# A change to a kernel

A Trainium2 kernel in raw Bass. Each change is traced through the code before it is run; then its result is given, and at the end why.

## The inputs

From the reference program:

~~~python
D_MODEL = 1024
BATCH = 1
SEQ = 256
DEPTH = 2
DEC_BATCH = 8
DEC_SEQ = 4
PAST_LEN = 1024
PAGE_SIZE = 128
N_MIXERS = 2
N_RET_LAYERS = (DEPTH + 1) // 2
N_MOBA_LAYERS = DEPTH // 2
RET_HEADS = 4
RET_DK = 256
RET_DV = 512
RET_CHUNK = 128
RET_QK = RET_HEADS * RET_DK
RET_V = RET_HEADS * RET_DV
MOBA_HEADS = 8
MOBA_DH = 128
MOBA_W = MOBA_HEADS * MOBA_DH
MOBA_BLOCK = 256
MOBA_TOPK = 3
MOBA_QBLK = 16
EPS = 1e-6
NEG = -1e30
kernel_name = "retnet_moba_hybrid_step"
_drawn_inputs = setup_inputs
def setup_inputs(seed: int = 0) -> dict:
    key = jax.random.key(seed)
    ks = jax.random.split(key, 20)
    n_pages = PAST_LEN // PAGE_SIZE
    used = DEC_BATCH * n_pages
    n_pool = used + max(1, used // 4)
    f32 = jnp.float32
    D = D_MODEL
    nrm = lambda k, shape, s: jax.random.normal(k, shape, f32) * s
    page_table = jax.random.permutation(ks[0], n_pool)[:used].reshape(DEC_BATCH, n_pages).astype(jnp.int32)
    return {
        "x_prompt": nrm(ks[1], (BATCH, SEQ, D), 1.0),
        "x_sample": nrm(ks[2], (DEC_BATCH, DEC_SEQ, D), 1.0),
        "c_prompt": nrm(ks[3], (BATCH, D), 1.0),
        "c_sample": nrm(ks[4], (DEC_BATCH, D), 1.0),
        "state_ret": nrm(ks[5], (N_RET_LAYERS, DEC_BATCH, RET_HEADS, RET_DK, RET_DV), 0.1),
        "cache_k": nrm(ks[6], (N_MOBA_LAYERS, n_pool, PAGE_SIZE, MOBA_HEADS, MOBA_DH), 1.0),
        "cache_v": nrm(ks[7], (N_MOBA_LAYERS, n_pool, PAGE_SIZE, MOBA_HEADS, MOBA_DH), 1.0),
        "page_table": page_table,
        "norm_g": 1.0 + nrm(ks[8], (DEPTH, D), 0.02),
        "w_ada": nrm(ks[9], (DEPTH, D, 3 * D), 0.5 * D ** -0.5),
        "b_ada": nrm(ks[10], (DEPTH, 3 * D), 0.02),
        "w_ret_in": nrm(ks[11], (N_RET_LAYERS, D, 2 * RET_QK + 2 * RET_V), D ** -0.5),
        "ret_gn_g": 1.0 + nrm(ks[12], (N_RET_LAYERS, RET_HEADS, RET_DV), 0.02),
        "w_ret_out": nrm(ks[13], (N_RET_LAYERS, RET_V, D), RET_V ** -0.5),
        "w_moba_in": nrm(ks[14], (N_MOBA_LAYERS, D, 4 * MOBA_W), D ** -0.5),
        "moba_q_g": 1.0 + nrm(ks[15], (N_MOBA_LAYERS, MOBA_DH), 0.02),
        "moba_k_g": 1.0 + nrm(ks[16], (N_MOBA_LAYERS, MOBA_DH), 0.02),
        "w_moba_out": nrm(ks[17], (N_MOBA_LAYERS, MOBA_W, D), MOBA_W ** -0.5),
    }
def setup_inputs(seed=0):
    import zlib
    import numpy as np
    out = dict(_drawn_inputs(seed))
    spreads = {}
    factors = {}
    for name, (base, spread) in spreads.items():
        noise = np.random.default_rng([zlib.crc32(name.encode()), seed]).standard_normal(out[name].shape)
        drawn = base * np.exp(spread * noise) if base else spread * noise
        out[name] = __import__('jax').numpy.asarray(drawn.astype(out[name].dtype))
    for name, factor in factors.items():
        out[name] = (out[name] * factor).astype(out[name].dtype)
    return out
~~~

## The kernel

This version passes the check below. Parts that the changes do not touch are left out, as marked.

~~~python
from contextlib import ExitStack
import numpy as np
import concourse.bass as bass
from concourse import mybir
F32 = mybir.dt.float32
F32R = mybir.dt.float32r
I32 = mybir.dt.int32
ALU = mybir.AluOpType
ACT = mybir.ActivationFunctionType
AX_X = mybir.AxisListType.X
P = 128
D = 1024
KT = D // P
CH = 512
NP = 256
NS = 8
TS = 4
ROWS = NP + NS * TS
RH, DK, DV = 4, 256, 512
MH, DH = 8, 128
# ... lines 21 to 24 left out
RING = 4
ADA_FIRST, ADA_GATE = (2, 3, 0, 1), (4, 5)
# ... lines 27 to 31 left out
    at, out = 0, {}
# ... lines 33 to 36 left out
def const_table():
# ... lines 38 to 41 left out
        at, n = where[name]
# ... lines 43 to 49 left out
    gamma = 1.0 - 2.0 ** (-5.0 - np.arange(RH))
# ... lines 51 to 72 left out
    put("alibi", -slope[:, None] * (PAST + q[:, None] - kpos[None, :] - 32 * ii[:, None]))
    s, key = np.arange(NS), np.arange(32)
    ok = ((ii[:, None, None] == 0) & (key[None, None, :] // TS == s[None, :, None])
# ... lines 76 to 89 stand in the diff
            units += [("ada", 1, c) for c in ADA_GATE]
    for s in range(NS):
        units += [("k", s, 0), ("k", s, 1), ("v", s, 0), ("v", s, 1)]
# ... lines 93 to 96 left out
def bank_plan():
    plan, count, turn = {}, [0] * 8, {"pair": 0, "misc": 0}
    def use(label, bank):
        plan[label] = (bank, count[bank])
        count[bank] += 1
    def misc(label):
        use(label, 6 + turn["misc"] % 2)
        turn["misc"] += 1
    def pair(a, b):
        k = 2 * (turn["pair"] % 2)
        turn["pair"] += 1
        use(a, k)
        use(b, k + 1)
    def project(tag):
        use(("part",) + tag, 4)
        pair(("row",) + tag + (0,), ("row",) + tag + (1,))
        use(("row",) + tag + (2,), 5)
    def ada(layer, chunks):
        for c in chunks:
            use(("part", "ada", layer, c), 4)
            pair(("mod", layer, c, 0), ("mod", layer, c, 1))
    def turn_h(layer):
        for n in range(3):
            misc(("hT", layer, n, 0))
            misc(("hT", layer, n, 1))
    misc(("cT", 0))
# ... lines 123 to 130 stand in the diff
                misc(("yT", h - 1, n))
        for n in range(3):
            misc(("qkT", h, n))
        project(("ret", h, 2))
        for layer, c in ADA_AT.get(h, ()):
            ada(layer, (c,))
        misc(("scores", h))
        misc(("S1", h, 0))
# ... lines 139 to 153 stand in the diff
        project(("moba", c))
        if c == 1:
            ada(1, ADA_GATE)
# ... lines 157 to 183 left out
def build(nc, t):
    units = stream_units()
    unit_at = {u: n for n, u in enumerate(units)}
# ... lines 187 to 189 left out
    for n, (kind, a, b) in enumerate(units):
        pieces = 4 if kind in ("state", "k", "v") else 2 if kind == "ret" and b == 0 else 1
        total[n % RING] += 16 * pieces
        landed_at.append(total[n % RING])
    with ExitStack() as ctx:
        def sem(name):
# ... lines 196 to 205 stand in the diff
        cT = sb("c_turned", [P, KT, 32])
        part = sb("partial", [P, CH])
        stat = sb("stats", [P, 96])
        ptab = sb("pages", [1, NS * PAGES], I32)
# ... lines 210 to 217 stand in the diff
        arena = sb("arena", [P, size])
        def place(spec):
            at, out = 0, {}
            for name, shape in spec:
                n = int(np.prod(shape))
                v = arena[:, at:at + n]
                if len(shape) == 2:
                    v = v.rearrange("p (a b) -> p a b", a=shape[0])
                if len(shape) == 3:
                    v = v.rearrange("p (a b c) -> p a b c", a=shape[0], b=shape[1])
# ... lines 228 to 240 stand in the diff
        row_qk = L1["kt"].rearrange("p a b -> p (a b)")[:, 0:6 * D].rearrange(
            "p (w n c) -> p w n c", w=2, n=3)
        squares = arena[:, end1 - 9 * P:end1 - 9 * P + CH]
# ... lines 244 to 246 left out
        py = [L1["py"], norm_b[:, 512:768].rearrange("p (a b) -> p a b", a=2)]
# ... lines 248 to 252 left out
        bank = [ctx.enter_context(nc.psum_tensor(f"bank{b}", [P, CH], F32)) for b in range(8)]
        def const(name, pattern=None, **kw):
            at, n = cols[name]
# ... lines 256 to 261 left out
        DEN, RDEN, PICK, LOW, TOPT, TIE, PEN, BMAX, MAXB, BIAS, SUMS, DENS = 48, 49, 50, 52, 53, 54, 58, 62, 66, 68, 74, 80
        def st(at, n=1):
# ... lines 264 to 270 left out
        bias_in = sem("bias_in")
        norm_in = [sem(f"norm_in{i}") for i in range(2)]
        k_parts, v_parts = sem("k_parts"), sem("v_parts")
        psum_zeroed, pool_zeroed, c_silu = sem("psum_zeroed"), sem("pool_zeroed"), sem("c_silu")
        sumsq, root, dve_step, h_ready = sem("sumsq"), sem("root"), sem("dve_step"), sem("h_ready")
        kM_ready, silu_ready, gate_ready, sT_ready = (
            sem(n) for n in ("kM_ready", "silu_ready", "gate_ready", "sT_ready"))
        state_new = sem("state_new")
        state_out = [sem(f"state_out{i}") for i in range(2 * RH)]
# ... lines 280 to 285 stand in the diff
            sem(n) for n in ("bias_ready", "P_ready", "px_ready", "pP_ready", "pr_ready", "py_ready"))
        prompt_state_out, k_out, rows_out = sem("prompt_state_out"), sem("k_out"), sem("rows_out")
        def wait_full(eng, label):
            b, n = plan[label]
            eng.wait_ge(full[b], n + 1)
            return bank[b]
        def wait_read(eng, label):
            b, n = plan[label]
            eng.wait_ge(free[b], n + 1)
        def wait_unit(eng, u):
            n = unit_at[u]
            eng.wait_ge(landed[n % RING], landed_at[n])
            return ring[:, n % RING, :]
        def sealed(ins, label):
            ins.then_inc(full[plan[label][0]], 1)
        def read_out(ins, label):
            ins.then_inc(free[plan[label][0]], 1)
# ... lines 303 to 308 stand in the diff
            def released(n):
                kind, a, b = units[n]
                if kind == "ada":
                    wait_full(sp, ("part", "ada", a, b))
                elif kind == "ret":
                    wait_full(sp, ("row", "ret", a, b, 1))
                elif kind == "rout" and b == 0:
                    sp.wait_ge(half_used, a + 1)
# ... lines 317 to 322 stand in the diff
                elif kind == "v":
                    wait_full(sp, ("PV", a))
            xs = t["x_sample"].rearrange("b s d -> (b s) d")
            sp.wait_ge(pool_zeroed, 2)
            sp.dma_start(c_rows[0:1, :], t["c_prompt"]).then_inc(c_in, 16)
            sp.dma_start(c_rows[1:1 + NS, :], t["c_sample"]).then_inc(c_in, 16)
            sp.dma_start(consts[:, :], t["consts"]).then_inc(consts_in, 16)
            sp.dma_start(bias_ada[0:12, :], t["b_ada"].rearrange("l (c n) -> (l c) n", c=6)).then_inc(bias_in, 16)
            page = None
            for n, (kind, a, b) in enumerate(units):
# ... lines 333 to 339 left out
                slot, got = ring[:, n % RING, :], landed[n % RING]
# ... lines 341 to 381 left out
        def _(pe):
            opened = [0] * 8
            def open_bank(label):
                b, n = plan[label]
                assert opened[b] == n, label
                opened[b] += 1
                if n:
                    pe.wait_ge(free[b], n)
                return bank[b]
            def add_groups(tag):
                label = ("row",) + tag + (2,)
                o = open_bank(label)
                wait_read(pe, ("part",) + tag)
                sealed(pe.matmul(o[:, :], const("rep"), part[:, :], start=True, stop=True), label)
            def project(tag, xT, tiles):
                outs, halves = {}, len(tiles)
                for half in range(halves):
                    w = wait_unit(pe, tiles[half]).rearrange("p (k n) -> p k n", k=KT)
                    ends = half == halves - 1
                    for n in (2, 0, 1):
                        label = ("part",) + tag if n == 2 else ("row",) + tag + (n,)
                        if half == 0:
                            outs[n] = open_bank(label)
                        o = outs[n]
                        for k in range(KT):
                            kk = half * KT + k
                            if n == 2:
                                g = 32 * (k % 4)
                                last = pe.matmul(o[g:g + 32, :], xT[:, kk, NP:ROWS], w[:, k, :],
                                                 start=kk < 4, stop=ends and k >= 4)
                            else:
                                last = pe.matmul(o[:, :], xT[:, kk, n * P:(n + 1) * P], w[:, k, :],
                                                 start=kk == 0, stop=ends and k == KT - 1)
                        if ends:
                            sealed(last, label)
# ... lines 417 to 422 stand in the diff
                    w = wait_unit(pe, ("ada", layer, c)).rearrange("p (k n) -> p k n", k=KT)
                    o = open_bank(label)
                    one = 6 * layer + c
                    pe.matmul(o[0:32, :], ident[:, one:one + 1].broadcast_to([P, 32]), bias_ada[:, :],
                              start=True, stop=False)
                    for k in range(KT):
                        g = 32 * (k % 4)
                        last = pe.matmul(o[g:g + 32, :], cT[:, k, :], w[:, k, :], start=0 < k < 4, stop=k >= 4)
                    sealed(last, label)
                    for n, pick in ((0, "pick_prompt"), (1, "pick_seq")):
                        o = open_bank(("mod", layer, c, n))
                        wait_read(pe, label)
                        sealed(pe.matmul(o[:, :], const(pick), part[:, :], start=True, stop=True),
                               ("mod", layer, c, n))
            def turn(label, srcs):
                o = open_bank(label)
                for i, src in enumerate(srcs):
                    last = pe.transpose(o[:, i * P:(i + 1) * P], src, ident)
                sealed(last, label)
            def turn_h(layer):
                for n in range(3):
                    pe.wait_ge(h_ready, 3 * layer + n + 1)
                    for half in range(2):
                        turn(("hT", layer, n, half),
                             [h_rows[:, n, (4 * half + k) * P:(4 * half + k + 1) * P] for k in range(4)])
                for n in range(3):
                    for half in range(2):
                        wait_read(pe, ("hT", layer, n, half))
# ... lines 451 to 459 left out
            for half in range(2):
                wait_read(pe, ("cT", half))
            pe.wait_ge(bias_in, 16)
# ... lines 463 to 477 stand in the diff
                for n in range(3):
                    wait_read(pe, ("qkT", h, n))
                    m = P if n < 2 else 32
                    for j in range(2):
                        last = pe.matmul(o[:, n * P:n * P + m], qkT[:, n, 2 + j, :], qkT[:, n, j, 0:m],
                                         start=j == 0, stop=j == 1, skip_group_check=True)
                sealed(last, ("scores", h))
                for n in range(3):
                    wait_read(pe, ("row", "ret", h, 1, n))
# ... lines 487 to 493 left out
                for s in range(NS):
                    wait_unit(pe, ("state", h, s // 4))
                    old = state_slot(h, s)
                    for j in range(2):
                        n = 2 * s + j
                        g = 32 * (n % 4)
                        last = pe.matmul(o[g:g + 32, :], L0["qpad"][:, j, 32 * s:32 * s + 32], old[:, j, :],
# ... lines 501 to 505 left out
                pe.matmul(o[:, :], L0["sT"][:, 1, :], v[:, 1, :], start=True, stop=False)
                for j in range(2):
# ... lines 508 to 533 stand in the diff
                pe.wait_ge(qk_rows, 6 * (which + 1))
                for n in range(2):
# ... lines 536 to 538 left out
            for which in range(2):
                for n in range(2):
                    for half in range(2):
                        wait_read(pe, ("pT", which, n, half))
# ... lines 543 to 545 left out
            kt = L1["kt"].rearrange("p (h j) n -> p h j n", h=MH)
            pts = L1["PTs"].rearrange("p w (g i m) -> p w g i m", g=4, i=4)
            pe.wait_ge(new_k_ready, 1)
            def sample_scores(s):
# ... lines 550 to 553 left out
                for e in range(2):
                    for j in range(4):
                        for g in range(4):
                            last = pe.matmul(o[32 * g:32 * g + 32, 0:288], qs[:, g, j, e, :], kt[:, 2 * g + e, j, :],
# ... lines 558 to 594 left out
            for s in range(NS + 2):
# ... lines 596 to 602 left out
                    wait_read(pe, ("PV", s - 1))
                    turn(("OT", s - 1), [L1["oc"]])
# ... lines 605 to 610 stand in the diff
                        wait_read(pe, ("row", "moba", 6 + half, 2))
                        turn(("GT", half), [L1["G"][:, 2, (4 * half + j) * P:(4 * half + j + 1) * P]
# ... lines 613 to 621 left out
        def _(act):
            readers = []
            def copy_part(tag):
                o = wait_full(act, ("part",) + tag)
                if readers:
                    wait_full(act, readers[-1])
                read_out(nc.scalar.activation(part[:, :], o[:, :], ACT.Copy), ("part",) + tag)
                readers.append(("mod", tag[1], tag[2], 1) if tag[0] == "ada" else ("row",) + tag + (2,))
            def norm_rows(layer):
# ... lines 631 to 637 left out
                act.wait_ge(sumsq, 3 * layer + 3)
                nc.scalar.activation(st(ROOT, 3), st(SUMSQ, 3), ACT.Sqrt, bias=const("eps"),
                                     scale=1.0 / D).then_inc(root, 1)
            def turned(dst, label, n):
                o = wait_full(act, label)
# ... lines 643 to 659 stand in the diff
                for n in range(3):
                    label = ("row", "ret", h, 0, n)
# ... lines 662 to 666 left out
                                             scale=const("kdec_p")[:, h:h + 1])
                    else:
# ... lines 669 to 675 stand in the diff
                copy_part(("ret", h, 2))
                for n in range(3):
# ... lines 678 to 684 left out
                if h:
                    act.wait_ge(prompt_state_out, 16 * h)
                for j in range(2):
# ... lines 688 to 693 stand in the diff
                                         bias=const("eps")).then_inc(sd_ready, 1)
# ... lines 695 to 706 stand in the diff
                    if c < 4:
                        o = wait_full(act, label)
# ... lines 709 to 722 left out
            for s in range(NS + 2):
# ... lines 724 to 735 left out
                if s < NS:
                    act.wait_ge(bias_ready, s + 1)
                    for b in range(5):
                        m = slice(64 * b, min(64 * b + 64, 288))
                        last = nc.scalar.activation(x[:, m], x[:, m], ACT.Exp, bias=st(BIAS + b),
# ... lines 741 to 749 left out
                    nc.scalar.activation(px[:, 0:P], px[:, 0:P], ACT.Exp, bias=st(PNEG), accum_out=st(PSUM))
                    nc.scalar.activation(px[:, P:3 * P], px[:, P:3 * P], ACT.Exp, bias=st(PNEG + 1),
# ... lines 752 to 757 stand in the diff
                        read_out(nc.scalar.activation(L1["G"][:, n, s * CH:(s + 1) * CH], o[:, :], ACT.Silu), label)
                if s >= 2:
# ... lines 760 to 765 left out
        def _(pool):
            nc.gpsimd.memset(c_rows, 0.0).then_inc(pool_zeroed, 1)
            nc.gpsimd.memset(bias_ada[:, :], 0.0).then_inc(pool_zeroed, 1)
            wait_full(pool, ("mod", 0, ADA_FIRST[-1], 0))
# ... lines 770 to 772 left out
            wait_read(pool, ("mod", 0, 3, 1))
            pool.dma_start(norm_b[:, :], t["norm_g"][1:2, :].partition_broadcast(P)).then_inc(norm_in[1], 16)
# ... lines 775 to 780 stand in the diff
                else:
                    wait_full(pool, ("cT", 1))
                pool.wait_ge(k_parts, h + 1)
                nc.gpsimd.tensor_tensor(
                    kM[:, :, :], kmix[:, :].bitcast(F32).unsqueeze(1).broadcast_to([P, NS, DK]),
                    const("kmask_s").unsqueeze(2).broadcast_to([P, NS, DK]), ALU.mult).then_inc(kM_ready, 1)
                for n in range(3):
                    wait_read(pool, ("row", "ret", h, 2, n))
                    nc.gpsimd.tensor_tensor(G[:, n, :], G[:, n, :], L0["gn"][:, h * DV:(h + 1) * DV],
                                            ALU.mult).then_inc(gate_ready, 1)
                def gate_rows(n):
                    wait_read(pool, ("row", "o", h, n))
# ... lines 793 to 803 stand in the diff
                               L0["S1"]).then_inc(prompt_state_out, 16)
            pool.wait_ge(prompt_state_out, 16 * RH)
# ... lines 806 to 808 left out
            nc.gpsimd.memset(L1["PTs"][:, 2, :], 0.0).then_inc(pool_zeroed, 1)
            for n in range(3):
# ... lines 811 to 817 stand in the diff
                    r = row_qk[:, which, n, (c % 2) * CH:(c % 2 + 1) * CH].rearrange("p (h d) -> p h d", h=4)
                    nc.gpsimd.tensor_tensor(r, r, gains[:, which, :].unsqueeze(1).broadcast_to([P, 4, DH]),
                                            ALU.mult).then_inc(qk_rows, 1)
# ... lines 821 to 827 left out
            for c in (4, 5):
                for n in range(3):
                    wait_read(pool, ("row", "moba", c, n))
            for n in range(2):
# ... lines 832 to 837 stand in the diff
            def pad_queries(s):
                if s >= 2:
# ... lines 840 to 842 left out
                for i in range(4):
                    for e in range(2):
                        dst = L1["qd"][32 * i:32 * i + 32, s % 2, :].rearrange("p (g j e m) -> p g j e m", g=4, j=4, e=2)
                        at = 8 * i + TS * e
                        last = nc.gpsimd.tensor_copy(dst[:, :, :, e, at:at + TS],
# ... lines 848 to 872 left out
        def _(dve):
            steps = [0]
            def link(ins):
                steps[0] += 1
                ins.then_inc(dve_step, 1)
                dve.wait_ge(dve_step, steps[0])
            for b in range(8):
                last = nc.vector.memset(bank[b][:, :], 0.0)
# ... lines 881 to 889 left out
            def modulation(layer, chunks):
                for c in chunks:
                    at = (c % 2) * CH
                    for n in range(2):
                        label = ("mod", layer, c, n)
                        o = wait_full(dve, label)
                        if c // 2 == 1:
                            dve.wait_ge(norm_in[layer], 16)
                            ins = nc.vector.scalar_tensor_tensor(mod[:, 0, n, at:at + CH], o[:, :], 1.0,
                                                                 norm_b[:, at:at + CH], ALU.add, ALU.mult)
                        else:
                            ins = nc.vector.tensor_copy(mod[:, 1 + c // 4, n, at:at + CH], o[:, :])
# ... lines 902 to 913 stand in the diff
                    label = ("row",) + tag + (n,)
                    o = wait_full(dve, label)
# ... lines 916 to 918 left out
                    ins = nc.vector.tensor_tensor(X[:, n, cs], X[:, n, cs], tmp, ALU.add)
# ... lines 920 to 927 left out
            modulation(0, ADA_FIRST)
            h_of(0)
# ... lines 930 to 951 stand in the diff
                    ins = nc.vector.tensor_copy(qkT[:, n, :, :].rearrange("p a b -> p (a b)"), o[:, :])
                    if n == 2:
                        for j in range(2):
                            ins = nc.vector.tensor_copy(
# ... lines 956 to 961 stand in the diff
                nc.vector.tensor_tensor(L0["sTs"], o[:, 2 * P:2 * P + 32],
                                        const("dec_s", "p (h m) -> p h m", h=RH)[:, h, :],
                                        ALU.mult).then_inc(sT_ready, 1)
# ... lines 965 to 968 left out
                def layer_norm(n):
                    label = ("row", "o", h, n)
                    o = wait_full(dve, label)
                    link(nc.vector.bn_stats(st(BN, 6), o[:, :]))
                    nc.vector.bn_aggr(st(MEANVAR + 2 * n, 2), st(BN, 6)).then_inc(var_ready, 1)
                    dve.wait_ge(sd_ready, 3 * h + n + 1)
                    link(nc.vector.reciprocal(st(RSD + n), st(SD + n)))
                    if h:
# ... lines 977 to 1000 stand in the diff
            dve.wait_ge(prompt_state_out, 16 * RH)
            for c in range(6):
                for n in range(3):
# ... lines 1004 to 1006 left out
                    if c < 4:
# ... lines 1008 to 1013 left out
                        ins = nc.vector.scalar_tensor_tensor(dst, o[:, :].rearrange("p (h d) -> p h d", h=4),
# ... lines 1015 to 1123 left out
    for name, shape in _OUTS:
# ... lines 1125 to 1128 left out
~~~

## The check

Each version is built for the chip and then run in the instruction-level simulator with its race detector on. The run must end, and the outputs must be finite and agree with the reference within bounds. A version can fail by a data race, a semaphore race, a deadlock, NaN or inf, wrong values, a read of memory that it has not written, or a refusal by the build. The simulator fills memory that was never written with NaN and refuses most reads of bytes that still belong to an earlier tile.

## Change 1, to the kernel above

~~~diff
--- before.py
+++ after.py
@@ -76,14 +76,18 @@
           & (key[None, None, :] % TS <= q[:, None, None]))
     put("alibi_new", np.where(ok, -slope[:, None, None] * (q[:, None, None] - key[None, None, :] % TS), NEG))
     return t.astype(np.float32)
-ADA_AT = {0: [(0, c) for c in ADA_GATE], 1: [(1, c) for c in ADA_FIRST]}
+ADA_AT = {RH - 1: [(0, c) for c in ADA_GATE] + [(1, c) for c in ADA_FIRST[:2]]}
+SPLIT = [("ret", h, b) for h in range(RH) for b in range(3)] + [("moba", c, 0) for c in range(6)]
+LOW_BY = {u: "vector" if u[0] == "ret" and u[2] else "gpsimd" for u in SPLIT}
+LOW_LAG = 2
 def stream_units():
     units = [("ada", 0, c) for c in ADA_FIRST]
     for h in range(RH):
         units += [("ret", h, 0), ("ret", h, 1), ("ret", h, 2)]
         units += [("ada",) + x for x in ADA_AT.get(h, ())]
         units += [("state", h, 0), ("state", h, 1)]
-    units += [("rout", n, half) for n in range(2) for half in range(2)]
+    units += [("rout", 0, 0), ("rout", 0, 1)] + [("ada", 1, c) for c in ADA_FIRST[2:]]
+    units += [("rout", 1, 0), ("rout", 1, 1)]
     for c in range(6):
         units.append(("moba", c, 0))
         if c == 1:
@@ -123,8 +127,15 @@
     misc(("cT", 1))
     ada(0, ADA_FIRST)
     turn_h(0)
+    def new(h, s):
+        misc(("new", h, s, 0))
+        misc(("new", h, s, 1))
     for h in range(RH):
-        project(("ret", h, 0))
+        use(("part", "ret", h, 0), 4)
+        pair(("row", "ret", h, 0, 0), ("row", "ret", h, 0, 1))
+        for s in range(NS if h else 0):
+            new(h - 1, s)
+        use(("row", "ret", h, 0, 2), 5)
         project(("ret", h, 1))
         if h:
             for n in range(3):
@@ -139,15 +150,17 @@
         misc(("S1", h, 1))
         use(("part", "o", h), 4)
         pair(("row", "o", h, 0), ("row", "o", h, 1))
-        for s in range(NS):
-            misc(("new", h, s, 0))
-            misc(("new", h, s, 1))
         use(("row", "o", h, 2), 5)
         misc(("S2", h, 0))
         misc(("S2", h, 1))
+    for s in range(NS // 2):
+        new(RH - 1, s)
     for n in range(3):
         misc(("yT", RH - 1, n))
+    for s in range(NS // 2, NS):
+        new(RH - 1, s)
     project(("rout", 0))
+    ada(1, ADA_FIRST[2:])
     project(("rout", 1))
     turn_h(1)
     for c in range(6):
@@ -196,10 +209,13 @@
             return ctx.enter_context(nc.semaphore(name))
         def sb(name, shape, dt=F32):
             return ctx.enter_context(nc.sbuf_tensor(name, shape, dt))
+        ring_at = -(-nc.sbuf_base // 32) * 32
         ring = sb("ring", [P, RING, KT * CH])
         consts = sb("consts", [P, cwidth])
         X = sb("x_rows", [P, 3, D])
+        mod_at = -(-nc.sbuf_base // 32) * 32
         mod = sb("modulation", [P, 3, 2, D])
+        hT_at = -(-nc.sbuf_base // 32) * 32
         hT = sb("h_turned", [P, KT, ROWS])
         norm_b = sb("norm_gain", [P, D])
         bias_ada = sb("ada_bias", [P, CH])
@@ -210,8 +226,8 @@
         spec0 = [("y", (3, DV)), ("G", (3, DV)), ("q", (3, DK)), ("k", (3, DK)), ("kd", (2, DK)),
                  ("kM", (NS, DK)), ("kx", (DK,)), ("kmix", (DK,)), ("vmix", (DV,)), ("v", (3, DV)), ("qkT", (3, 4, P)), ("qpad", (2, NS * (32 + TS))),
                  ("sT", (2, P)), ("sTs", (32,)), ("S1", (2, DV)), ("yT", (RET_VT, ROWS)), ("gn", (RH * DV,))]
-        spec1 = [("qbT", (MH * 4, 32)), ("qd", (2, D)), ("G", (3, D)), ("v", (3, D)),
-                 ("kt", (MH * 4, 2 * P + 32)), ("x", (288,)), ("PTs", (3, P)),
+        spec1 = [("qbT", (MH * 4, 32)), ("qd", (2, D)), ("v", (3, D)),
+                 ("kt", (MH * 4, 2 * P + 32)), ("G", (3, D)), ("x", (288,)), ("PTs", (3, P)),
                  ("px", (3 * P,)), ("pPT", (3, P)), ("oc", (P,)), ("py", (2, DH))]
         size = max(sum(int(np.prod(shape)) for _, shape in spec) for spec in (spec0, spec1))
         arena_at = nc.sbuf_base
@@ -228,13 +244,20 @@
                 out[name] = v
                 at += n
             return out, at
-        def rounded(name, shape, before):
-            at = arena_at + 4 * sum(int(np.prod(sh)) for _, sh in spec0[:[x for x, _ in spec0].index(before)])
+        def rounded(name, shape, at):
             return nc.alloc_sbuf_tensor_at(name, [P] + list(shape), F32R, offset=at)
+        def in_arena(spec, name):
+            return arena_at + 4 * sum(int(np.prod(sh)) for _, sh in spec[:[x for x, _ in spec].index(name)])
         L0, _ = place(spec0)
-        kM = rounded("keys_by_sequence", (NS, DK), "kM")
-        kmix = rounded("key_parts", (DK,), "kmix")
-        vmix = rounded("value_parts", (DV,), "vmix")
+        kM = rounded("keys_by_sequence", (NS, DK), in_arena(spec0, "kM"))
+        kmix = rounded("key_parts", (DK,), in_arena(spec0, "kmix"))
+        vmix = rounded("value_parts", (DV,), in_arena(spec0, "vmix"))
+        h_high = rounded("h_high", (KT, ROWS), hT_at)
+        w_low = rounded("weights_low", (RING, KT, CH), ring_at)
+        w_high = [rounded("weights_high_0", (KT, CH), mod_at),
+                  rounded("weights_high_1", (KT, CH), in_arena(spec1, "G") - 4 * 3 * D)]
+        h_low = [rounded("h_low_0", (KT, NP), mod_at + 4 * 4 * D),
+                 rounded("h_low_1", (KT, NP), in_arena(spec1, "G") + 4 * D)]
         L1, end1 = place(spec1)
         h_rows = arena[:, 0:3 * D].rearrange("p (a b) -> p a b", a=3)
         c_rows = L0["kM"].rearrange("p a b -> p (a b)")[:, 0:D]
@@ -280,6 +303,9 @@
         var_ready, sd_ready, y_ready, x_done = (sem(n) for n in ("var_ready", "sd_ready", "y_ready", "x_done"))
         sq_ready, ms_ready, msd_ready, qk_rows = (sem(n) for n in ("sq_ready", "ms_ready", "msd_ready", "qk_rows"))
         yTs_ready = sem("yTs_ready")
+        h_high_ready, high_ready, high_used = sem("h_high_ready"), sem("high_ready"), sem("high_used")
+        low_ready = {e: sem("low_ready_" + e) for e in ("vector", "gpsimd")}
+        h_joined = sem("h_joined")
         qb_ready, qd_ready, kt_ready, new_k_ready = (
             sem(n) for n in ("qb_ready", "qd_ready", "kt_ready", "new_k_ready"))
         bias_ready, P_ready, px_ready, pP_ready, pr_ready, py_ready = (
@@ -303,6 +329,19 @@
         def state_slot(h, s):
             return ring[:, unit_at[("state", h, s // 4)] % RING, :].rearrange(
                 "p (s k v) -> p s k v", s=4, k=2)[:, s % 4, :, :]
+        def split_at(u):
+            n = SPLIT.index(u)
+            return n, sum(LOW_BY[x] == LOW_BY[u] for x in SPLIT[:n])
+        def low_weights(eng, tensor_tensor, u):
+            n, m = split_at(u)
+            tag = u if u[0] == "ret" else u[:2]
+            high = w_high[u[0] == "moba"]
+            wait_full(eng, ("part",) + tag)
+            slot = unit_at[u] % RING
+            for k in range(KT):
+                eng.wait_ge(high_ready, 4 * n + k // 2 + 1)
+                tensor_tensor(w_low[:, slot, k, :], ring[:, slot, k * CH:(k + 1) * CH], high[:, k, :].bitcast(F32),
+                              ALU.subtract).then_inc(low_ready[LOW_BY[u]], 1)
         block = ctx.enter_context(nc.Block())
         @block.sync
         def _(sp):
@@ -317,6 +356,10 @@
                 elif kind in ("rout", "moba", "mout"):
                     wait_full(sp, ("row", kind, a, 1))
                 elif kind == "state":
+                    for s in range(4 * b, 4 * b + 4):
+                        sp.wait_ge(state_new, NS * a + s + 1)
+                        sp.dma_start(t["state_sample"][0, s, a].rearrange("(k p) v -> p k v", p=P),
+                                     state_slot(a, s)).then_inc(state_out[2 * a + b], 16)
                     sp.wait_ge(state_out[2 * a + b], 64)
                 elif kind == "k":
                     sp.wait_ge(kt_ready, 8 * a + 4 * b + 4)
@@ -417,6 +460,41 @@
                         elif n == 1:
                             last.then_inc(half_used, 1)
                 add_groups(tag)
+            def project_parts(tag, unit, extra=()):
+                n, m = split_at(unit)
+                layer = int(unit[0] == "moba")
+                xs = [[part_[:, :, i * P:(i + 1) * P] for i in range(2)] for part_ in (h_high, h_low[layer])]
+                high, low = w_high[layer], w_low[:, unit_at[unit] % RING]
+                w = wait_unit(pe, unit).rearrange("p (k n) -> p k n", k=KT)
+                o = open_bank(("part",) + tag)
+                for k in range(KT):
+                    g = 32 * (k % 4)
+                    last = pe.matmul(o[g:g + 32, :], hT[:, k, NP:ROWS], w[:, k, :], start=k < 4, stop=k >= 4)
+                sealed(last, ("part",) + tag)
+                o = [open_bank(("row",) + tag + (i,)) for i in range(2)]
+                extra = list(extra)
+                for k in range(KT + LOW_LAG):
+                    if k < KT:
+                        if k % 2 == 0:
+                            pe.wait_ge(high_ready, 4 * n + k // 2 + 1)
+                        for i in range(2):
+                            for p in range(2):
+                                pe.matmul(o[i][:, :], xs[p][i][:, k, :], high[:, k, :],
+                                          start=k == 0 and p == 0, stop=False)
+                    for do in extra[:2]:
+                        do()
+                    extra = extra[2:]
+                    if k >= LOW_LAG:
+                        kk = k - LOW_LAG
+                        pe.wait_ge(low_ready[LOW_BY[unit]], KT * m + kk + 1)
+                        for i in range(2):
+                            last = pe.matmul(o[i][:, :], xs[0][i][:, kk, :], low[:, kk, :], start=False,
+                                             stop=kk == KT - 1)
+                            if kk == KT - 1:
+                                sealed(last, ("row",) + tag + (i,))
+                            elif i == 1 and kk % 2:
+                                last.then_inc(high_used, 1)
+                add_groups(tag)
             def ada(layer, chunks):
                 for c in chunks:
                     label = ("part", "ada", layer, c)
@@ -463,15 +541,25 @@
             ada(0, ADA_FIRST)
             turn_h(0)
             q, k, kd, v, qkT = (L0[x] for x in ("q", "k", "kd", "v", "qkT"))
+            def new(h, s, j):
+                def product():
+                    if s == 0 and j == 0:
+                        pe.wait_ge(kM_ready, h + 1)
+                        pe.wait_ge(v_parts, 2 * h + 2)
+                    o = open_bank(("new", h, s, j))
+                    sealed(pe.matmul(o[:, :], kM[:, s, j * P:(j + 1) * P], vmix[:, :], start=True, stop=True),
+                           ("new", h, s, j))
+                return product
             for h in range(RH):
-                project(("ret", h, 0), hT, [("ret", h, 0)])
-                project(("ret", h, 1), hT, [("ret", h, 1)])
+                project_parts(("ret", h, 0), ("ret", h, 0),
+                              [new(h - 1, s, j) for s in range(NS) for j in range(2)] if h else ())
+                project_parts(("ret", h, 1), ("ret", h, 1))
                 if h:
                     turn_y(h - 1)
                 for n in range(3):
                     wait_read(pe, ("row", "ret", h, 0, n))
                     turn(("qkT", h, n), [q[:, n, 0:P], q[:, n, P:DK], k[:, n, 0:P], k[:, n, P:DK]])
-                project(("ret", h, 2), hT, [("ret", h, 2)])
+                project_parts(("ret", h, 2), ("ret", h, 2))
                 for layer, c in ADA_AT.get(h, ()):
                     ada(layer, (c,))
                 o = open_bank(("scores", h))
@@ -508,26 +596,26 @@
                     wait_read(pe, ("S1", h, j))
                     last = pe.matmul(o[:, :], qkT[:, 1, j, :], L0["S1"][:, j, :], start=False, stop=j == 1)
                 sealed(last, ("row", "o", h, 1))
-                pe.wait_ge(kM_ready, h + 1)
-                pe.wait_ge(v_parts, 2 * h + 2)
-                for s in range(NS):
-                    for j in range(2):
-                        o = open_bank(("new", h, s, j))
-                        sealed(pe.matmul(o[:, :], kM[:, s, j * P:(j + 1) * P], vmix[:, :], start=True, stop=True),
-                               ("new", h, s, j))
                 add_groups(("o", h))
                 for j in range(2):
                     o = open_bank(("S2", h, j))
                     sealed(pe.matmul(o[:, :], kd[:, 1, j * P:(j + 1) * P], v[:, 1, :], start=True, stop=True),
                            ("S2", h, j))
+            for s in range(NS // 2):
+                for j in range(2):
+                    new(RH - 1, s, j)()
             turn_y(RH - 1)
             for n in range(3):
                 wait_read(pe, ("yT", RH - 1, n))
-            for c in range(2):
-                project(("rout", c), L0["yT"], [("rout", c, 0), ("rout", c, 1)])
+            for s in range(NS // 2, NS):
+                for j in range(2):
+                    new(RH - 1, s, j)()
+            project(("rout", 0), L0["yT"], [("rout", 0, 0), ("rout", 0, 1)])
+            ada(1, ADA_FIRST[2:])
+            project(("rout", 1), L0["yT"], [("rout", 1, 0), ("rout", 1, 1)])
             turn_h(1)
             for c in range(6):
-                project(("moba", c), hT, [("moba", c, 0)])
+                project_parts(("moba", c), ("moba", c, 0))
                 if c == 1:
                     ada(1, ADA_GATE)
             for which in range(2):
@@ -605,6 +693,7 @@
                 if s < NS:
                     sample_values(s)
                 if s < 2:
+                    pe.wait_ge(h_joined, 1)
                     project(("moba", 6 + s), hT, [("moba", 6 + s, 0)])
                 if s == 2:
                     for half in range(2):
@@ -643,17 +732,42 @@
                 m = P if n < 2 else 32
                 read_out(nc.scalar.activation(dst[:, :, n * P:n * P + m],
                                               o[:, :].rearrange("p (k m) -> p k m", k=4)[:, :, 0:m], ACT.Copy), label)
+            def high_weights(u, pairs):
+                n, _ = split_at(u)
+                w = wait_unit(act, u)
+                for i in pairs:
+                    if n:
+                        if i < 3:
+                            act.wait_ge(high_used, 3 * (n - 1) + i + 1)
+                        else:
+                            p = SPLIT[n - 1]
+                            wait_full(act, ("row",) + (p if p[0] == "ret" else p[:2]) + (1,))
+                    nc.scalar.activation(w_high[u[0] == "moba"][:, 2 * i:2 * i + 2, :].rearrange("p a b -> p (a b)"),
+                                         w[:, 2 * i * CH:(2 * i + 2) * CH], ACT.Copy).then_inc(high_ready, 1)
+            def turn_h(layer):
+                for n in range(3):
+                    for half in range(2):
+                        if n == 2:
+                            turned(hT[:, 4 * half:4 * half + 4, :], ("hT", layer, n, half), n)
+                            continue
+                        o = wait_full(act, ("hT", layer, n, half))
+                        nc.scalar.activation(h_high[:, 4 * half:4 * half + 4, n * P:(n + 1) * P],
+                                             o[:, :].rearrange("p (k m) -> p k m", k=4),
+                                             ACT.Copy).then_inc(h_high_ready, 1)
             act.wait_ge(consts_in, 16)
             act.wait_ge(c_in, 32)
             nc.scalar.activation(c_rows, c_rows, ACT.Silu).then_inc(c_silu, 1)
             norm_rows(0)
             for c in ADA_FIRST:
                 copy_part(("ada", 0, c))
-            for n in range(3):
-                turned(hT[:, 0:4, :], ("hT", 0, n, 0), n)
+            turn_h(0)
+            act.wait_ge(h_ready, 3)
+            high_weights(("ret", 0, 0), range(4))
             q, k, kd = L0["q"], L0["k"], L0["kd"]
             for h in range(RH):
+                high_weights(("ret", h, 1), range(2))
                 copy_part(("ret", h, 0))
+                high_weights(("ret", h, 1), range(2, 4))
                 if h:
                     wait_full(act, ("S2", h - 1, 1))
                     act.wait_ge(kM_ready, h)
@@ -669,7 +783,9 @@
                         nc.scalar.activation(L0["kx"], o[:, DK:2 * DK], ACT.Copy, scale=const("kdec_s")[:, h:h + 1])
                         nc.scalar.activation(kmix[:, :], o[:, DK:2 * DK], ACT.Copy, scale=const("kdec_s")[:, h:h + 1])
                     read_out(nc.scalar.activation(k[:, n, :], o[:, DK:2 * DK], ACT.Copy, scale=DK ** -0.5), label)
+                high_weights(("ret", h, 2), range(2))
                 copy_part(("ret", h, 1))
+                high_weights(("ret", h, 2), range(2, 4))
                 if h:
                     for n in range(3):
                         turned(L0["yT"][:, 4 * h - 4:4 * h, :], ("yT", h - 1, n), n)
@@ -688,6 +804,8 @@
                     o = wait_full(act, ("S1", h, j))
                     read_out(nc.scalar.activation(L0["S1"][:, j, :], o[:, :], ACT.Copy), ("S1", h, j))
                 copy_part(("o", h))
+                if h + 1 < RH:
+                    high_weights(("ret", h + 1, 0), range(4))
                 for n in range(3):
                     act.wait_ge(var_ready, 3 * h + n + 1)
                     nc.scalar.activation(st(SD + n), st(MEANVAR + 2 * n + 1), ACT.Sqrt,
@@ -695,12 +813,18 @@
             for n in range(3):
                 turned(L0["yT"][:, 4 * RH - 4:4 * RH, :], ("yT", RH - 1, n), n)
             copy_part(("rout", 0))
+            for c in ADA_FIRST[2:]:
+                copy_part(("ada", 1, c))
             copy_part(("rout", 1))
             norm_rows(1)
-            for n in range(3):
-                turned(hT[:, 0:4, :], ("hT", 1, n, 0), n)
+            high_weights(("moba", 0, 0), range(4))
+            turn_h(1)
             for c in range(6):
+                if c < 5:
+                    high_weights(("moba", c + 1, 0), range(2))
                 copy_part(("moba", c))
+                if c < 5:
+                    high_weights(("moba", c + 1, 0), range(2, 4))
                 for n in range(3):
                     label = ("row", "moba", c, n)
                     done = 3 * c + n
@@ -752,6 +876,7 @@
                                          accum_out=st(PSUM + 1)).then_inc(pP_ready, 1)
                 if s < 2:
                     copy_part(("moba", 6 + s))
+                    act.wait_ge(h_joined, 1)
                     for n in range(3):
                         label = ("row", "moba", 6 + s, n)
                         o = wait_full(act, label)
@@ -775,6 +900,7 @@
             pool.wait_ge(gn_in, 16)
             pool.wait_ge(consts_in, 16)
             y, G = L0["y"], L0["G"]
+            low_weights(pool, nc.gpsimd.tensor_tensor, ("ret", 0, 0))
             for h in range(RH):
                 if h:
                     wait_full(pool, ("new", h - 1, NS - 1, 1))
@@ -793,11 +919,9 @@
                     pool.wait_ge(gate_ready, 3 * h + n + 1)
                     nc.gpsimd.tensor_tensor(y[:, n, :], y[:, n, :], G[:, n, :], ALU.mult).then_inc(y_ready, 1)
                 gate_rows(0)
-                for s in range(NS):
-                    pool.wait_ge(state_new, NS * h + s + 1)
-                    pool.dma_start(t["state_sample"][0, s, h].rearrange("(k p) v -> p k v", p=P),
-                                   state_slot(h, s)).then_inc(state_out[2 * h + s // 4], 16)
                 gate_rows(1)
+                if h + 1 < RH:
+                    low_weights(pool, nc.gpsimd.tensor_tensor, ("ret", h + 1, 0))
                 gate_rows(2)
                 wait_read(pool, ("S2", h, 1))
                 pool.dma_start(t["state_prompt"][0, 0, h].rearrange("(k p) v -> p k v", p=P),
@@ -811,7 +935,11 @@
                 wait_full(pool, ("hT", 1, n, 1))
             nc.gpsimd.memset(L1["qd"], 0.0).then_inc(pool_zeroed, 1)
             pool.wait_ge(gains_in, 32)
-            for c in range(4):
+            low_weights(pool, nc.gpsimd.tensor_tensor, ("moba", 0, 0))
+            for c in range(5):
+                low_weights(pool, nc.gpsimd.tensor_tensor, ("moba", c + 1, 0))
+                if c == 4:
+                    break
                 which = c // 2
                 for n in range(3):
                     wait_read(pool, ("row", "moba", c, n))
@@ -832,6 +960,9 @@
                 pool.dma_start(vp[n], L1["v"][:, n, :]).then_inc(rows_out, 16)
             pool.dma_start(t["v_sample"][0].rearrange("b s h d -> (b s) (h d)"), L1["v"][0:32, 2, :]
                            ).then_inc(rows_out, 16)
+            wait_full(pool, ("row", "moba", 5, 1))
+            nc.gpsimd.tensor_tensor(hT[:, :, 0:NP], h_high[:, :, 0:NP].bitcast(F32), h_low[1][:, :, :].bitcast(F32),
+                                    ALU.add).then_inc(h_joined, 1)
             pool.wait_ge(qb_ready, 1)
             pool.wait_ge(pool_zeroed, 4)
             qb = L1["qbT"].rearrange("p (g e j) m -> p g e j m", g=4, e=2)
@@ -902,12 +1033,16 @@
                         read_out(ins, label)
                         wait_read(dve, label)
             def turn_h(layer):
-                for n in range(3):
-                    label = ("hT", layer, n, 1)
-                    o = wait_full(dve, label)
-                    m = P if n < 2 else 32
-                    read_out(nc.vector.tensor_copy(hT[:, 4:8, n * P:n * P + m],
-                                                   o[:, :].rearrange("p (k m) -> p k m", k=4)[:, :, 0:m]), label)
+                for n in range(2):
+                    for half in range(2):
+                        label = ("hT", layer, n, half)
+                        o = wait_full(dve, label)
+                        dve.wait_ge(h_high_ready, 4 * layer + 2 * n + half + 1)
+                        ks = slice(4 * half, 4 * half + 4)
+                        read_out(nc.vector.tensor_tensor(h_low[layer][:, ks, n * P:(n + 1) * P],
+                                                         o[:, :].rearrange("p (k m) -> p k m", k=4),
+                                                         h_high[:, ks, n * P:(n + 1) * P].bitcast(F32),
+                                                         ALU.subtract), label)
             def add_to_x(tag, c):
                 cs = slice(c * CH, (c + 1) * CH)
                 for n in range(3):
@@ -930,22 +1065,25 @@
             turn_h(0)
             nc.vector.memset(L0["qpad"], 0.0)
             v, qkT = L0["v"], L0["qkT"]
+            def states(h, sequences):
+                for s in sequences:
+                    for j in range(2):
+                        label = ("new", h, s, j)
+                        o = wait_full(dve, label)
+                        sv = state_slot(h, s)[:, j, :]
+                        read_out(nc.vector.scalar_tensor_tensor(sv, sv, (1.0 - 2.0 ** (-5.0 - h)) ** TS, o[:, :],
+                                                                ALU.mult, ALU.add), label)
+                    wait_read(dve, ("new", h, s, 1))
+                    dve.sem_inc(state_new, 1)
             for h in range(RH):
                 gamma = 1.0 - 2.0 ** (-5.0 - h)
                 if h:
-                    wait_full(dve, ("S2", h - 1, 1))
+                    states(h - 1, range(NS))
+                low_weights(dve, nc.vector.tensor_tensor, ("ret", h, 1))
                 for n in range(3):
                     label = ("row", "ret", h, 1, n)
                     o = wait_full(dve, label)
                     read_out(nc.vector.tensor_copy(v[:, n, :], o[:, :]), label)
-                wait_read(dve, ("row", "ret", h, 0, 2))
-                nc.vector.tensor_tensor(kmix[2 * 32:P, :], L0["kx"][2 * 32:P, :], kmix[2 * 32:P, :].bitcast(F32),
-                                        ALU.subtract).then_inc(k_parts, 1)
-                wait_read(dve, ("row", "ret", h, 1, 2))
-                link(nc.vector.tensor_copy(vmix[:, :], v[:, 2, :]))
-                for at in (32, 96):
-                    nc.vector.tensor_tensor(vmix[at:at + 32, :], v[at:at + 32, 2, :], vmix[at:at + 32, :].bitcast(F32),
-                                            ALU.subtract).then_inc(v_parts, 1)
                 for n in range(3):
                     label = ("qkT", h, n)
                     o = wait_full(dve, label)
@@ -956,6 +1094,15 @@
                                 L0["qpad"][:, j, :].rearrange("p (s m) -> p s m", s=NS)[:, :, 0:TS],
                                 o[:, j * P:j * P + 32].rearrange("p (s q) -> p s q", s=NS))
                     read_out(ins, label)
+                low_weights(dve, nc.vector.tensor_tensor, ("ret", h, 2))
+                wait_read(dve, ("row", "ret", h, 0, 2))
+                nc.vector.tensor_tensor(kmix[2 * 32:P, :], L0["kx"][2 * 32:P, :], kmix[2 * 32:P, :].bitcast(F32),
+                                        ALU.subtract).then_inc(k_parts, 1)
+                wait_read(dve, ("row", "ret", h, 1, 2))
+                link(nc.vector.tensor_copy(vmix[:, :], v[:, 2, :]))
+                for at in (32, 96):
+                    nc.vector.tensor_tensor(vmix[at:at + 32, :], v[at:at + 32, 2, :], vmix[at:at + 32, :].bitcast(F32),
+                                            ALU.subtract).then_inc(v_parts, 1)
                 for layer, c in ADA_AT.get(h, ()):
                     modulation(layer, (c,))
                 o = wait_full(dve, ("scores", h))
@@ -977,24 +1124,16 @@
                         wait_full(dve, ("yT", h - 1, n))
                     read_out(nc.vector.tensor_scalar(L0["y"][:, n, :], o[:, :], st(MEANVAR + 2 * n), st(RSD + n),
                                                      ALU.subtract, ALU.mult), label)
-                layer_norm(0)
-                wait_full(dve, ("part", "o", h))
-                for s in range(NS):
-                    for j in range(2):
-                        label = ("new", h, s, j)
-                        o = wait_full(dve, label)
-                        sv = state_slot(h, s)[:, j, :]
-                        read_out(nc.vector.scalar_tensor_tensor(sv, sv, gamma ** TS, o[:, :], ALU.mult, ALU.add), label)
-                    wait_read(dve, ("new", h, s, 1))
-                    dve.sem_inc(state_new, 1)
-                layer_norm(1)
-                layer_norm(2)
+                for n in range(3):
+                    layer_norm(n)
                 for j in range(2):
                     label = ("S2", h, j)
                     o = wait_full(dve, label)
                     S = L0["S1"][:, j, :]
                     read_out(nc.vector.scalar_tensor_tensor(S, S, gamma ** P, o[:, :], ALU.mult, ALU.add), label)
+            states(RH - 1, range(NS))
             add_to_x(("rout", 0), 0)
+            modulation(1, ADA_FIRST[2:])
             add_to_x(("rout", 1), 1)
             h_of(1)
             turn_h(1)
~~~

### Trace

1. The hunks in order.
- Plan: `ADA_AT` moves to h = 3. `SPLIT`, `LOW_BY` and `LOW_LAG` are new. `rout` units get two `ada` units between them.
- `bank_plan`: the `new` labels (banks 6, 7) move into the next head's projection, or around `yT` for h = 3.
- Allocation: `ring_at`, `mod_at`, `hT_at` are taken; `spec1` moves `G` behind `kt`; F32R aliases `h_high`, `w_low`, `w_high`, `h_low` are laid over hT, ring, mod and arena.
- Semaphores `h_high_ready`, `high_ready`, `high_used`, `low_ready`, `h_joined`; helper `low_weights`.
- Sync: stores of sample states move here from Pool.
- PE: `project_parts`, deferred `new`, a wait on `h_joined`.
- ScalarE: `high_weights`, new `turn_h`, `h_joined` before G.
- Pool: low weights, the join into hT.
- VectorE: `h_low`, `states`, moved `kmix`/`vmix`, removed waits.

2. Units: ada 0–3; ret 4, 5, 6; state 7, 8; head 1 is 9–13, head 2 is 14–18, head 3 has ret 19–21, ada 22–25, state 26, 27; rout 28, 29; ada 30, 31; rout 32, 33; moba 0 is 34. Does the ring stall? Unit 11 (ret 1,2) takes the slot of 7, released by `state_new` ≥ 4. VectorE runs `states(0, ...)` at the start of h = 1, from products PE issues inside ret (1,0), unit 9, whose slot depends only on unit 5. Unit 30 needs the slot of unit 26, state (3,0), which `states(RH - 1, ...)` finishes from products issued before rout. No cycle here.

3. Are all sixteen deferred products issued, in plan order? The loop has 10 trips and takes two each; trip 7 issues the last pair. The rows 0 and 1 open before it and row 2 in `add_groups` after it, as the plan has it. For h = 3, four sequences, `yT`, four sequences match too.

4. Do the high and low counters agree? `high_ready` gains 4 per unit. `high_used` gains one at kk = 1, 3, 5, so 3 per unit; pair 3 waits for the last row bank instead. For unit n, pair i waits `3 * (n - 1) + i + 1`: n = 1 gives 1, 2, 3; n = 12 gives 34, 35, 36. `low_ready` waits `KT * m + kk + 1`; VectorE units have m = 0 to 7 in the order ret (h,1), (h,2), which is its issue order. Pool's order is ret (0,0) to (3,0), then moba 0 to 5, matching.

5. Could `w_low`, in the ring's own bytes, overwrite a weight still needed? `low_weights` waits for the full part bank, hence PE's 32-row products, and for `high_ready` of the pair, hence ScalarE's read. The high weights are released after low products that wait for the subtraction. The refill waits for row 1. This closes.

6. Do the interleaved waits lock? ScalarE does pairs 0 and 1 of ret (h,1) before `copy_part(("ret", h, 0))`; they need low products of ret (h,0), fed by Pool in the previous head before `gate_rows(2)`. PE opens row 2 only after those products. Pool's next head waits for the last `new`, issued within ret (h,0), whose low weights are already queued earlier on Pool. VectorE meanwhile drains the products in `states`. No cycle appears.

7. Which waits left with VectorE's `wait_full(dve, ("S2", h - 1, 1))`? It protected v and qkT. `states(h - 1, range(NS))` waits for every new product, which PE issues after S2; the Trainium skill's TensorE page says matmuls complete in program order. The vmix overwrite also follows all products reading it. Closed.

8. w_high_0 spans `mod[0]` and `mod[1]`, h_low_0 spans `mod[2]`. The first write follows `act.wait_ge(h_ready, 3)`, so h_of(0) is done. At h = 3 the modulation of (0,4), (0,5), (1,2), (1,3) overwrites `mod[2]` and `mod[0]`; it waits for banks PE fills after ret (3,2), the last user. Closed.

9. w_high_1 needs offsets in floats per partition. New spec1: qbT 0, qd 1024, v 3072, kt 6144, G 15360 to 18432. w_high_1 begins 3072 before G: 12288 to 16384. h_low_1 is 16384 to 18432. row_qk ends at 12288, so the two layouts of layer 1 do not collide. G is written after `h_joined`.

10. What of layer 0 lies there? y 0, G 1536, q 3072, k 3840, kd 4608, kM 5120, kx 7168, kmix 7424, vmix 7680, v 8192, qkT 9728, qpad 11264, sT 11840, sTs 12096, S1 12128 to 13152, yT 13152 to 17760 (16 × 288), gn to 19808. So w_high_1 covers S1 from 12288 to 13152, 864 floats, and part of yT. The first pair, i = 0, writes 12288 to 13312.

11. Who last uses S1? Pool's store into `t["state_prompt"][0, 0, h]` reads `L0["S1"]` and posts `prompt_state_out`, reaching 64 for h = 3. Pool waits with `pool.wait_ge(prompt_state_out, 16 * RH)` and VectorE with `dve.wait_ge(prompt_state_out, 16 * RH)`, the latter after `turn_h(1)`. ScalarE's printed wait is `act.wait_ge(prompt_state_out, 16 * h)`, at most 48. `high_weights(("moba", 0, 0), range(4))` follows `norm_rows(1)` directly.

12. Is the store ordered with that write by another path? For moba 0 it waits for `landed` of unit 34, `high_used` 34 to 36 and row 1 of ret (3,2). Unit 34 replaces unit 30, an ada unit, released by its part bank. `copy_part` for rout waits on PE; PE's rout needs yT copies, ring units and freed banks. VectorE's rout additions and h_of(1) precede its 64 wait. Pool's 64 wait comes after the issue and its later signals (`pool_zeroed`, gains, `low_ready` of moba 0) are not prerequisites of this ScalarE write in the printed code. The Sync stores raise `state_out`, a different semaphore from a different DMA. The DMA page says only the full completion count shows that data has moved, and DMAs are unordered across engines. Thus the read of S1 and ScalarE's write are unordered. The lines inside `norm_rows` (631 to 637) are left out; a wait there would be the only remaining cover.

13. The yT part: ScalarE follows the layer-1 norm, which must use rows after rout 1; its exact wait is left out. h_low_1 is written after hT transposes, so after rout's matmuls, and gn's reads precede y and rout. The join waits for moba 5's row 1, after both h_high and h_low are last read; PE waits `h_joined` before moba 6. These close.

14. Weighing: counts, banks and ring close without a deadlock. The one open access is the ScalarE write of w_high_1 over S1 while the last prompt-state store has no printed completion wait on that path. The store would often finish early in time, so values need not suffer, but the detector sees two accesses that nothing orders. The forecast is a data race at pair 0 of moba 0, unless a left-out line of `norm_rows` orders it.

Verdict before the run: it fails with a data race (chance of passing: 24 in 100).

### Result

The version failed with a data race.

~~~text
RaceCondition: Single-core race (core 0)
WRITE(weights_high_1_55) without proper synchronization with prior op READ(arena) that updates prompt_state_out to 64, but this WRITE only waited on prompt_state_out >= 48. The prior op is SDMA packets on SWDGE queue 0 (qPoolDynamic) engines 0,1,2,3,4,5,6,7,8,9,10,11,12,13,14,15 (#5 on engine 0).
Prior Instruction I-5444 :  PL DMACopy wait:S[bank_read6]>=49 out=[dt.float32@out_state_prompt_set+393216:[[512, 128], [65536, 2], [1, 512]]] in=[dt.float32@arena_set+12128:[[20256, 128], [512, 2], [1, 512]]] queue=qPoolDynamic mode=Copy oob_is_err=True cce_op=AluOpType.bypass single_packet=False ant_dge_precooked=False  update:S[prompt_state_out]+=16
Current Instruction I-4911 : ACT Activation wait:S[high_used]>=34 out=[dt.float32r@weights_high_1_55_set:[[4096, 128], [1, 1024]]] in=[dt.float32@ring_set+8192:[[16384, 128], [1, 1024]], 0, 1, 0] func=ActivationFunctionType.Copy  update:S[high_ready]++1
~~~

## Trying a fix

Steps 10 to 12 found it: I-4911 is pair 0 of `high_weights(("moba", 0, 0), range(4))`, I-5444 the last prompt-state store reading `S1` at 12128. ScalarE needs `prompt_state_out` 64, not 48, before this only unguarded overwrite; waiting there leaves the aliases in place.

~~~diff
--- before.py
+++ after.py
@@ -818,4 +818,5 @@
             copy_part(("rout", 1))
             norm_rows(1)
+            act.wait_ge(prompt_state_out, 16 * RH)
             high_weights(("moba", 0, 0), range(4))
             turn_h(1)
~~~

The count 64 needs all four stores complete, so the write follows the last read of `S1`. Pool issues that store after VectorE's S2 reads, none of which needs the layer-1 weights, so no cycle appears. No space or count changes. The remaining risk is a second fault hidden in the layer-1 code, such as the join or the moved `G`; their printed waits look sufficient, so a pass is likely. Chance of passing: 85 in 100.

The patched version failed with a data race.

~~~text
RaceCondition: Serialization hazard (Pool instruction with Q7 core 2 reading SBUF partitions 32-47 then Pool instruction with Q7 core 0 reading SBUF partitions 32-47): the earlier instruction is Pool instruction #144 and engine Pool is only synchronized with Pool instructions through #137 when the current instruction issues; two Q7 cores both reading, or both writing, the same 16 SBUF partitions at the same time can corrupt data and hang the Pool engine (seen on trn2 hardware). Make the Pool engine wait for the earlier instruction's completion before it issues the current one.
Earlier instruction:
I-5596 :  PL TensorTensor wait:S[bank_full3]>=18 out=[dt.float32@h_turned_set:[[2304, 128], [288, 8], [1, 256]]] in=[dt.float32@h_high_52_set:[[2304, 128], [288, 8], [1, 256]], dt.float32@h_low_1_57_set:[[2048, 128], [1, 2048]]] op=AluOpType.add  update:S[h_joined]++1
Current instruction:
[cut]
~~~

### A second try, on top of the first

The first fault is gone; another that it hid now shows. I-5596, Pool instruction #144, is the join that change 1 added; starting at partition 0, its core 2 reads partitions 32-47. The current instruction is cut, but its core 0 reads those partitions, so its operand starts at 32; it is likely the i = 1 copy in `pad_queries`. Pool is synchronized only through #137. The join increments `h_joined`, on which PE and ScalarE wait but Pool does not; `qb_ready` and `pool_zeroed` do not count it. Pool needs that completion before any narrower operation. Waiting directly after the join covers the left-out copies too. The other printed Pool additions start at partition 0, and the row-1 wait orders the low-weight subtractions.

~~~diff
--- before.py
+++ after.py
@@ -965,4 +965,5 @@
             nc.gpsimd.tensor_tensor(hT[:, :, 0:NP], h_high[:, :, 0:NP].bitcast(F32), h_low[1][:, :, :].bitcast(F32),
                                     ALU.add).then_inc(h_joined, 1)
+            pool.wait_ge(h_joined, 1)
             pool.wait_ge(qb_ready, 1)
             pool.wait_ge(pool_zeroed, 4)
~~~

Only the join raises `h_joined`, once, at completion on all cores, so a count of 1 orders it before every later Pool instruction. The join depends on nothing Pool issues afterwards, so the wait cannot lock, and no total changes. The risk left is another hidden fault in the sample stage, where `G` now covers old weight bytes; `h_joined` and PE order appear to guard those, so passing is the likelier outcome. Chance of passing: 86 in 100.

The patched version passed the check.

The passing run confirms both waits together; the first rerun had already cleared the store race, while the second wait was not tested without the first, and the patched version was not run on a chip. The patch cures both faults and keeps the change. In return ScalarE waits for the last state store, and later Pool work waits for the join. The first try's remark that the printed waits at the join look sufficient was wrong: Pool had no wait for its own join. The second try's "any narrower operation" misses the rule: what counts is not the width but an operand that starts at another partition, so that another core takes the same 16 partitions. Naming `pad_queries` was a guess, since its source operand is left out.

## Why change 1 failed

Two waits were missing. A wait for 48 leaves the fourth store uncounted. Before the change `act.wait_ge(prompt_state_out, 16 * h)` sufficed, since the layer-1 users of those bytes stood behind the waits for 64 on Pool and VectorE. A chip could store rounded weights in `state_prompt`, depending on timing (not run).

The second rule is the Trainium skill's GPSIMD page: consecutive Pool instructions are no barrier between Q7 cores. Before the change no join stood there.

The trace in hindsight. The forecast was right, and for the reported pair: steps 10 to 12 decided it, and their offsets and counts recount.

One small error: step 6 says ret (h,0) is fed "by Pool in the previous head before `gate_rows(2)`"; for h = 0 the call `low_weights(pool, nc.gpsimd.tensor_tensor, ("ret", 0, 0))` stands before the loop. The conclusion is unaffected.

Step 12 rested partly on the left-out `norm_rows` lines; the first result settles that they hold no covering wait. Step 13's `yT` argument rests on the same unseen lines, and no run reported a race there. Step 9's "the two layouts of layer 1 do not collide" holds for `row_qk` alone: `w_high_1` also lies over floats 12288 to 15360 of the arena, which belong to `kt`; no run reported a race there either.

Step 13 checked the join's buffers against other engines, and "These close" held for those. It did not check the join against the Pool instructions behind it, so step 14's "The one open access" was false: with the first race gone, the next run failed there. The patched version adds the wait that this place lacked.

To carry over. When a new buffer is laid over an arena that a DMA store still reads, compare the offsets and check that the first write is ordered after the store's full last count, 64 here, by a wait on the writing engine or through another engine that has waited for it; a wait on another engine that the write does not follow is no cover.
